# A change to a kernel

A Trainium2 kernel in Tile. Each change is traced through the code before it is run; then its result is given, and at the end why.

## The reference

~~~python
import numpy as np
def setup_inputs():
    batch, seq, dim = 32, 1024, 2048
    return {
        "grad_output": np.random.randn(batch, seq, dim).astype(np.float32),
    }
def reference(grad_output: np.ndarray) -> np.ndarray:
    return np.sum(grad_output, axis=(0, 1)).astype(np.float32)
import numpy as _np_drawn
_drawn = setup_inputs
def setup_inputs():
    _np_drawn.random.seed(23049383)
    return _drawn()
~~~

## The kernel

This version passes the check below.

~~~python
from contextlib import ExitStack
import concourse.bass as bass
import concourse.tile as tile
from concourse import mybir
from concourse._compat import with_exitstack
P = 128
ROWS = 8
RING = 3
GROUPS = 4
RIGHT = 512
@with_exitstack
def kernel_body(
    ctx: ExitStack,
    tc: tile.TileContext,
    grad_output: bass.AP,
    out: bass.AP,
):
    nc = tc.nc
    fp32 = mybir.dt.float32
    D = out.shape[-1]
    flat = grad_output.rearrange("b s d -> (b s) d")
    R = flat.shape[0]
    assert R % (P * ROWS) == 0
    n_tiles = R // (P * ROWS)
    left = D - RIGHT
    lw, rw = left // GROUPS, RIGHT // GROUPS
    G = P // GROUPS
    io = ctx.enter_context(tc.tile_pool(name="io", bufs=RING))
    const = ctx.enter_context(tc.tile_pool(name="const", bufs=1))
    psum = ctx.enter_context(
        tc.tile_pool(name="psum", bufs=1, space=bass.MemoryType.PSUM)
    )
    ones = const.tile([P, G], fp32)
    nc.vector.memset(ones[:], 1.0)
    accl = psum.tile([P, 512], fp32, tag="accl", name="accl")
    accr = psum.tile([P, 512], fp32, tag="accr", name="accr")
    resl = const.tile([P, lw], fp32)
    resr = const.tile([P, rw], fp32)
    n_rows = (n_tiles - 1) + ROWS
    seen = {"l": 0, "r": 0}
    def add_left(row):
        seen["l"] += 1
        for g in range(GROUPS):
            nc.tensor.matmul(
                accl[g * G : (g + 1) * G, :lw],
                lhsT=ones[:],
                rhs=row[:, g * lw : (g + 1) * lw],
                start=seen["l"] == 1,
                stop=seen["l"] == n_rows,
                tile_position=(0, g * G),
            )
    def add_right(row):
        seen["r"] += 1
        for g in range(GROUPS):
            nc.tensor.matmul(
                accr[g * G : (g + 1) * G, :rw],
                lhsT=ones[:],
                rhs=row[:, left + g * rw : left + (g + 1) * rw],
                start=seen["r"] == 1,
                stop=seen["r"] == n_rows,
                tile_position=(0, g * G),
            )
    for i in range(n_tiles - 1):
        T = io.tile([P, ROWS * D], fp32, tag="T", name=f"t{i}")
        src = flat[i * P * ROWS : (i + 1) * P * ROWS].rearrange(
            "(p m) d -> p (m d)", p=P
        )
        nc.sync.dma_start(out=T[:], in_=src)
        m = ROWS // 2
        while m >= 1:
            nc.vector.tensor_tensor(
                out=T[:, : m * D],
                in0=T[:, : m * D],
                in1=T[:, m * D : 2 * m * D],
                op=mybir.AluOpType.add,
            )
            m //= 2
        add_left(T[:, :D])
        add_right(T[:, :D])
    T = io.tile([P, ROWS * D], fp32, tag="T", name="tail")
    base = (n_tiles - 1) * P * ROWS
    for r in range(ROWS):
        src = flat[base + r * P : base + (r + 1) * P]
        row = T[:, r * D : (r + 1) * D]
        if r < ROWS - 1:
            nc.sync.dma_start(out=row, in_=src)
        else:
            nc.sync.dma_start(out=row[:, :left], in_=src[:, :left])
            nc.sync.dma_start(out=row[:, left:], in_=src[:, left:])
        add_left(row)
        add_right(row)
    nc.scalar.copy(out=resl[:], in_=accl[:, :lw])
    nc.scalar.dma_start(
        out=out[:left].rearrange("(g w) -> g w", g=GROUPS), in_=resl[::G, :]
    )
    nc.vector.tensor_copy(out=resr[:], in_=accr[:, :rw])
    nc.sync.dma_start(
        out=out[left:].rearrange("(g w) -> g w", g=GROUPS), in_=resr[::G, :]
    )
_INS = ['grad_output']
_OUTS = [((2048,), 'float32')]
def kernel(**inputs):
    import numpy as _np
    import concourse.bacc as _bacc
    import concourse.tile as _tile
    from concourse import mybir as _mybir
    from concourse.bass_utils import run_bass_kernel_spmd as _run
    nc = _bacc.Bacc("TRN2", target_bir_lowering=False, num_devices=1)
    arrays, args = {}, []
    for name in _INS:
        a = _np.ascontiguousarray(inputs[name])
        if a.dtype.kind in "iu":
            a = a.astype(_np.int64)
        arrays[f"in_{name}_dram"] = a
        args.append(nc.dram_tensor(f"in_{name}_dram", a.shape, _mybir.dt.from_np(a.dtype), kind="ExternalInput").ap())
    for i, (shape, dtype) in enumerate(_OUTS):
        dt = _mybir.dt.from_np(_np.dtype(dtype))
        args.append(nc.dram_tensor(f"out_{i}_dram", shape, dt, kind="ExternalOutput").ap())
    with _tile.TileContext(nc) as tc:
        kernel_body(tc, *args)
    r = _run(nc, [arrays], core_ids=[0])
    got = tuple(r.results[0][f"out_{i}_dram"] for i in range(len(_OUTS)))
    return got[0]
~~~

## The check

Each version is built for the chip and then run in the instruction-level simulator with its race detector on. The run must end, and the outputs must be finite and agree with the reference within bounds. A version can fail by a data race, a semaphore race, a deadlock, NaN or inf, wrong values, a read of memory that it has not written, or a refusal by the build. The simulator fills memory that was never written with NaN and refuses most reads of bytes that still belong to an earlier tile. Tile gives a tile its slot at its first write; tiles of one tag take their slots in the order in which the code first writes them, while other ready work may be reordered; a deadlock over slots is found when the kernel is built.

## Change 1, to the kernel above

~~~diff
--- before.py
+++ after.py
@@ -6,8 +6,10 @@
 P = 128
 ROWS = 8
 RING = 3
+KEEP = 2
 GROUPS = 4
 RIGHT = 512
+FILL = 24
 @with_exitstack
 def kernel_body(
     ctx: ExitStack,
@@ -21,82 +23,142 @@
     flat = grad_output.rearrange("b s d -> (b s) d")
     R = flat.shape[0]
     assert R % (P * ROWS) == 0
-    n_tiles = R // (P * ROWS)
+    n_bulk = R // (P * ROWS) - 1
     left = D - RIGHT
     lw, rw = left // GROUPS, RIGHT // GROUPS
     G = P // GROUPS
-    io = ctx.enter_context(tc.tile_pool(name="io", bufs=RING))
-    const = ctx.enter_context(tc.tile_pool(name="const", bufs=1))
+    W = ROWS * D
+    io = ctx.enter_context(tc.tile_pool(name="io", bufs=1))
     psum = ctx.enter_context(
         tc.tile_pool(name="psum", bufs=1, space=bass.MemoryType.PSUM)
     )
-    ones = const.tile([P, G], fp32)
-    nc.vector.memset(ones[:], 1.0)
-    accl = psum.tile([P, 512], fp32, tag="accl", name="accl")
-    accr = psum.tile([P, 512], fp32, tag="accr", name="accr")
-    resl = const.tile([P, lw], fp32)
-    resr = const.tile([P, rw], fp32)
-    n_rows = (n_tiles - 1) + ROWS
-    seen = {"l": 0, "r": 0}
-    def add_left(row):
-        seen["l"] += 1
+    ring = io.tile([P, RING * W], fp32, name="ring")
+    ones = io.tile([P, G], fp32, name="ones")
+    zero = io.tile([P, 512], fp32, name="zero")
+    resl = io.tile([P, lw], fp32, name="resl")
+    resr = io.tile([P, rw], fp32, name="resr")
+    accl = psum.tile([P, 512], fp32, name="accl")
+    accr = psum.tile([P, 512], fp32, name="accr")
+    full = [tc.alloc_semaphore(f"full{s}") for s in range(RING)]
+    tail = [tc.alloc_semaphore(f"tail{r}") for r in range(ROWS + 1)]
+    cons = tc.alloc_semaphore("cons")
+    folded = tc.alloc_semaphore("folded")
+    free = tc.alloc_semaphore("free")
+    summed = tc.alloc_semaphore("summed")
+    copied = tc.alloc_semaphore("copied")
+    stored = tc.alloc_semaphore("stored")
+    def add_left(row, start=False, stop=False):
         for g in range(GROUPS):
-            nc.tensor.matmul(
+            ins = nc.tensor.matmul(
                 accl[g * G : (g + 1) * G, :lw],
                 lhsT=ones[:],
                 rhs=row[:, g * lw : (g + 1) * lw],
-                start=seen["l"] == 1,
-                stop=seen["l"] == n_rows,
+                start=start,
+                stop=stop,
                 tile_position=(0, g * G),
+                skip_group_check=True,
             )
-    def add_right(row):
-        seen["r"] += 1
+        return ins
+    def add_right(row, start=False, stop=False):
         for g in range(GROUPS):
-            nc.tensor.matmul(
+            ins = nc.tensor.matmul(
                 accr[g * G : (g + 1) * G, :rw],
                 lhsT=ones[:],
                 rhs=row[:, left + g * rw : left + (g + 1) * rw],
-                start=seen["r"] == 1,
-                stop=seen["r"] == n_rows,
+                start=start,
+                stop=stop,
                 tile_position=(0, g * G),
+                skip_group_check=True,
             )
-    for i in range(n_tiles - 1):
-        T = io.tile([P, ROWS * D], fp32, tag="T", name=f"t{i}")
-        src = flat[i * P * ROWS : (i + 1) * P * ROWS].rearrange(
-            "(p m) d -> p (m d)", p=P
-        )
-        nc.sync.dma_start(out=T[:], in_=src)
-        m = ROWS // 2
-        while m >= 1:
-            nc.vector.tensor_tensor(
-                out=T[:, : m * D],
-                in0=T[:, : m * D],
-                in1=T[:, m * D : 2 * m * D],
-                op=mybir.AluOpType.add,
-            )
-            m //= 2
-        add_left(T[:, :D])
-        add_right(T[:, :D])
-    T = io.tile([P, ROWS * D], fp32, tag="T", name="tail")
-    base = (n_tiles - 1) * P * ROWS
-    for r in range(ROWS):
-        src = flat[base + r * P : base + (r + 1) * P]
-        row = T[:, r * D : (r + 1) * D]
-        if r < ROWS - 1:
-            nc.sync.dma_start(out=row, in_=src)
-        else:
-            nc.sync.dma_start(out=row[:, :left], in_=src[:, :left])
-            nc.sync.dma_start(out=row[:, left:], in_=src[:, left:])
+        return ins
+    def add_row(row, whole=True):
         add_left(row)
-        add_right(row)
-    nc.scalar.copy(out=resl[:], in_=accl[:, :lw])
-    nc.scalar.dma_start(
-        out=out[:left].rearrange("(g w) -> g w", g=GROUPS), in_=resl[::G, :]
-    )
-    nc.vector.tensor_copy(out=resr[:], in_=accr[:, :rw])
-    nc.sync.dma_start(
-        out=out[left:].rearrange("(g w) -> g w", g=GROUPS), in_=resr[::G, :]
-    )
+        return add_right(row)
+    with tc.tile_critical():
+        for i in range(n_bulk):
+            s = i % RING
+            if i >= RING:
+                nc.sync.wait_ge(free, i - RING + 1)
+            nc.sync.dma_start(
+                out=ring[:, s * W : (s + 1) * W],
+                in_=flat[i * P * ROWS : (i + 1) * P * ROWS].rearrange(
+                    "(p m) d -> p (m d)", p=P
+                ),
+            ).then_inc(full[s], 16)
+        s = n_bulk % RING
+        nc.sync.wait_ge(free, n_bulk - RING + 1)
+        base = n_bulk * P * ROWS
+        rows = [ring[:, s * W + r * D : s * W + (r + 1) * D] for r in range(ROWS)]
+        for r in range(ROWS):
+            src = flat[base + r * P : base + (r + 1) * P]
+            if r < ROWS - 1:
+                nc.sync.dma_start(out=rows[r], in_=src).then_inc(tail[r], 16)
+            else:
+                nc.sync.dma_start(out=rows[r][:, :left], in_=src[:, :left]).then_inc(
+                    tail[r], 16
+                )
+                nc.sync.dma_start(out=rows[r][:, left:], in_=src[:, left:]).then_inc(
+                    tail[r + 1], 16
+                )
+        nc.vector.memset(ones[:], 1.0)
+        nc.vector.memset(zero[:], 0.0).then_inc(cons, 1)
+        def fold(s):
+            nc.vector.wait_ge(full[s], 16).then_inc(full[s], -16)
+            m = ROWS // 2
+            while m >= KEEP:
+                if m < ROWS // 2:
+                    nc.vector.drain()
+                ins = nc.vector.tensor_tensor(
+                    out=ring[:, s * W : s * W + m * D],
+                    in0=ring[:, s * W : s * W + m * D],
+                    in1=ring[:, s * W + m * D : s * W + 2 * m * D],
+                    op=mybir.AluOpType.add,
+                )
+                m //= 2
+            ins.then_inc(folded, 1)
+        with nc.vector.Fori(0, n_bulk // RING):
+            for s in range(RING):
+                fold(s)
+        for i in range(n_bulk // RING * RING, n_bulk):
+            fold(i % RING)
+        nc.tensor.wait_ge(cons, 1)
+        for g in range(GROUPS):
+            nc.tensor.matmul(accl[g * G : (g + 1) * G, :lw], lhsT=ones[:], rhs=zero[:, :lw],
+                             start=True, stop=False, tile_position=(0, g * G), skip_group_check=True)
+        for g in range(GROUPS):
+            nc.tensor.matmul(accr[g * G : (g + 1) * G, :rw], lhsT=ones[:], rhs=zero[:, :rw],
+                             start=True, stop=False, tile_position=(0, g * G), skip_group_check=True)
+        def sum_fold(s):
+            nc.tensor.wait_ge(folded, 1).then_inc(folded, -1)
+            for r in range(KEEP):
+                ins = add_row(ring[:, s * W + r * D : s * W + (r + 1) * D])
+            ins.then_inc(free, 1)
+        with nc.tensor.Fori(0, n_bulk // RING):
+            for s in range(RING):
+                sum_fold(s)
+        for r in range(ROWS - 1):
+            nc.tensor.wait_ge(tail[r], 16)
+            add_row(rows[r])
+            if r == ROWS - 3:
+                for i in range(n_bulk // RING * RING, n_bulk):
+                    sum_fold(i % RING)
+        nc.tensor.wait_ge(tail[ROWS - 1], 16)
+        add_left(rows[ROWS - 1], stop=True).then_inc(summed, 1)
+        nc.tensor.wait_ge(tail[ROWS], 16)
+        add_right(rows[ROWS - 1], stop=True).then_inc(summed, 1)
+        nc.scalar.wait_ge(summed, 1)
+        nc.scalar.copy(out=resl[:], in_=accl[:, :lw]).then_inc(copied, 1)
+        nc.scalar.wait_ge(copied, 1)
+        nc.scalar.dma_start(
+            out=out[:left].rearrange("(g w) -> g w", g=GROUPS), in_=resl[::G, :]
+        ).then_inc(stored, 16)
+        nc.vector.wait_ge(summed, 2)
+        nc.vector.tensor_copy(out=resr[:], in_=accr[:, :rw]).then_inc(cons, 1)
+        nc.sync.wait_ge(cons, 2)
+        nc.sync.dma_start(
+            out=out[left:].rearrange("(g w) -> g w", g=GROUPS), in_=resr[::G, :]
+        ).then_inc(stored, 16)
+        nc.sync.wait_ge(stored, 32)
 _INS = ['grad_output']
 _OUTS = [((2048,), 'float32')]
 def kernel(**inputs):
~~~

### Trace

1. Hunks in order.
- Constants: `KEEP = 2`; `FILL = 24` is never used.
- `n_bulk` = 32768/1024 − 1 = 31, `W` = 16384. One SBUF pool with `bufs=1` holds `ring`, `ones`, `zero`, `resl`, `resr`; PSUM holds `accl`, `accr`.
- Hand semaphores: `full[0..2]`, `tail[0..8]`, `cons`, `folded`, `free`, `summed`, `copied`, `stored`.
- `add_left`/`add_right` take explicit flags and return the last matmul.
- All work moves into `tc.tile_critical()`, so every wait that Tile generated between these instructions is gone, among them load before fold, fold before matmul, matmul before reload, memset before matmul, copy before store.
- SP: bulk loads into slot `i % 3`, then tail rows. DVE: memsets, two-level fold in a `Fori`. PE: zero seeding, `sum_fold` in a `Fori`, tail rows. Then evacuation and stores.

2. Space, in bytes per partition: ring 3·16384·4 = 196608, ones 128, zero 2048, resl 1536, resr 512; total 200832 = 196.1 KiB. The usable size is about 208 KiB, so nearly 12 KiB remain. PSUM takes two banks.

3. SP loads and `free`. Trips 0–2 fill slots 0–2 without a wait. Trip 3 waits `free >= 1`, trip 15 (slot 0) waits 13, trip 30 (slot 0) waits 28. `free` rises once per `sum_fold`, on the last matmul of the tile, and is never lowered. Value k means tiles 0..k−1 are summed, since matmuls finish in program order (the Trainium skill, "TensorE: Matmul & The Clock Gate"). Trip 30 overwrites tile 27 and needs 28: exact. The DVE accesses of tile 27 precede `folded`, which precedes those matmuls. The tail uses slot 31 % 3 = 1, last held by tile 28, and waits `free >= 29`: exact. PE's loop of 10·3 = 30 tiles supplies up to 30 before any tail wait, so SP cannot stall for ever.

4. `full[s]`. One DMA per slot is in flight. `nc.vector.wait_ge(full[s], 16).then_inc(full[s], -16)` returns it to 0. Can load i+3 increment before the decrement for tile i? The chain is decrement, fold i, `folded`, PE, `free`, SP wait, DMA issue. The decrement comes first on every schedule, and each wait sees exactly one DMA's 16.

5. The fold. m = 4: rows 0–3 += rows 4–7; drain; m = 2: rows 0–1 += rows 2–3; m = 1 < `KEEP` ends the loop. The drain orders the same-engine read after write. The m = 2 instruction carries `folded`, and it follows the drain, so both are complete at the increment. `sum_fold` reads rows 0 and 1, which together hold all eight. The next fold touches another slot. Tile 30 is folded after the loop in slot 0, which agrees with the load.

6. The memsets. `nc.vector.memset(ones[:], 1.0)` carries no increment; only `memset(zero...)` raises `cons`. PE waits `cons >= 1` and reads both. Does the completion of the second imply the first? The Trainium skill, "PSUM — Partial Sum Buffer", states that the VectorE queue is strict FIFO and that an engine-attached increment fires on completion. An in-order pipe finishing the `zero` write has passed the `ones` write. That supports order, though completion order for VectorE is not stated outright; a residual risk of a reported race on `ones` stays.

7. `folded`, a counter raised by DVE and lowered by PE: `nc.tensor.wait_ge(folded, 1).then_inc(folded, -1)`.
- Start: slots 0–2 load freely. DVE folds tile 0: value 1. DVE then folds tile 1 as soon as `full[1]` is 16; nothing makes it wait for PE's decrement for tile 0.
- So increment number 2 and decrement number 1 are unordered: the value runs 1, 0, 1 or 1, 2, 1.
- Middle: fold 16 waits only on load 16, which needs `free >= 14`, i.e. decrement 14 (tile 13). Its increment, number 17, is unordered with the waits and decrements for tiles 14 and 15.
- Last: tile 30's token is taken after tail row 5.
- By counting, the k-th wait passes only after k increments, which come in order from one engine, so the data is ready on any schedule. But the wait for tile 0 at threshold 1 is not ordered with the increment for tile 1, and the wait for tile 1 passes on a value formed by an increment and a decrement from two engines with no edge between them. Unlike `full[s]`, no line closes this. It fits the description of an increment not ordered with a wait. An increment unordered with a wait also exists for the monotone `free`, where it is harmless; the difference here is the non-monotone value.

8. PSUM accumulation. Each seeding matmul has `start=True` and writes zeros to one quadrant, `g*32`, of its own bank; the clear covers only that quadrant. All later matmuls add. Rows added: 31·2 folded rows plus 8 tail rows; the order of tile 30 after tail row 5 changes only rounding. `zero[:, :384]` and `zero[:, :128]` are inside the written 512 columns. `tail[7]` covers the left 1536 columns of row 7 and `tail[8]` the right 512, matching the two waits. Values are right.

9. Evacuation. ScalarE waits `summed >= 1`, set on the last `accl` matmul; PE afterwards writes only `accr`, another bank. The second increment follows the first on PE, so `accl` is final whichever is seen. VectorE waits 2 and reads `accr`, apart from ScalarE's bank. The ACT store waits `copied`. SP waits `cons >= 2`: memset plus `tensor_copy`, both needed. `stored >= 32` needs both stores in full, and they write disjoint parts of `out`.

10. Build. Whether the build accepts `Fori`, `alloc_semaphore`, `skip_group_check` and an increment of −16 attached to a wait is left unjudged. Eighteen semaphores fit among 256. Counts balance on all engines, so no hang follows.

11. Weighing. Data accesses are ordered, apart from the small doubt on `ones`, and the sums are complete. The only open ordering is on `folded`: an up-and-down counter whose increments run up to three tiles ahead of the decrements, from the first two tiles onward. Its counting is sound: each token stands for one finished fold in order, and every access it guards is ready at the k-th pass. A semaphore race report there is the leading fault if any, and it is possible rather than certain, because no schedule lets a wait pass before its fold. The riskiest new access is PE's read of slot rows 0–1, closed by `ins.then_inc(folded, 1)` with the matching wait; the reload is closed by `nc.sync.wait_ge(free, i - RING + 1)`. The forecast is a narrow pass, with a semaphore race as the next most likely result.

Verdict before the run: it passes the check (chance of passing: 50 in 100).

### Result

The version passed the check.

## Why change 1 passed

A near version failed with a data race:

~~~text
RaceCondition: Single-core race (core 0)
READ(ring_61) without proper synchronization with prior op WRITE(ring_61) which is DVE instruction #3, but this READ is only synchronized with DVE instructions through #0.
Prior Instruction I-147 : DVE TensorTensor out=[dt.float32@ring_61_set:[[49152, 128], [1, 8192]]] in=[dt.float32@ring_61_set:[[49152, 128], [1, 8192]], dt.float32@ring_61_set+8192:[[49152, 128], [1, 8192]]] op=AluOpType.add 
Current Instruction I-148 : DVE TensorTensor out=[dt.float32@ring_61_set:[[49152, 128], [1, 4096]]] in=[dt.float32@ring_61_set:[[49152, 128], [1, 4096]], dt.float32@ring_61_set+4096:[[49152, 128], [1, 4096]]] op=AluOpType.add  update:S[folded]++1
~~~

From that version to this one:

~~~diff
--- before.py
+++ after.py
@@ -107,4 +107,6 @@
             m = ROWS // 2
             while m >= KEEP:
+                if m < ROWS // 2:
+                    nc.vector.drain()
                 ins = nc.vector.tensor_tensor(
                     out=ring[:, s * W : s * W + m * D],
@@ -121,5 +123,4 @@
             fold(i % RING)
         nc.tensor.wait_ge(cons, 1)
-        add_left(zero, start=True) if False else None
         for g in range(GROUPS):
             nc.tensor.matmul(accl[g * G : (g + 1) * G, :lw], lhsT=ones[:], rhs=zero[:, :lw],
~~~

The fragile place is `fold`. Inside `tc.tile_critical()` synchronization is by hand, and the m = 2 add reads what the m = 4 add just wrote on the same engine. `if m < ROWS // 2: nc.vector.drain()` stands between them.

The near version lacked those two lines, and its message names this pair. The only other differing line, `add_left(zero, start=True) if False else None`, never calls `add_left`. I-147 writes 8192 elements (4·2048) of `ring_61`. I-148 reads 4096 elements (2·2048) at offsets 0 and +4096, both inside that range, and carries `update:S[folded]++1`.

The rule comes from the message: a VectorE read must be synchronized with an earlier VectorE write of the same bytes, and program order is not enough. The Trainium skill, "VectorE: DVE Perf Modes", agrees: the automatic pipeline flush after each op does not make a same-engine read after write safe. It names a semaphore, an intervening op or strict ordering as remedies, not an explicit drain. The Trainium skill, "PSUM — Partial Sum Buffer", states that a drain instruction waits for the engine to go fully idle.

The original kernel had a like chain of `tensor_tensor` adds, one level longer (down to m = 1), without a drain; there Tile generated the waits. Slot reuse holds through `wait_ge(free, i - RING + 1)`, and the tail's wait of 29 covers tile 28 in slot 1. Chip behaviour: not run.

The trace in hindsight. Step 5 decided it: "The drain orders the same-engine read after write", the pair in the near version's message. Steps 3 and 4 closed slot reuse.

Step 7 suspected `folded`, and step 6 the `ones` memset without an increment. Both stand in the version that passed, and the checker reported neither. The original kernel has no `folded`; it has the same `ones` memset, but there Tile generated the wait. Step 7's own count had shown that no wait passes before its fold, yet the doubt was weighed as heavily as the pass. Step 6 rested on an inference about VectorE completion order, which stays open for the chip. Step 10 left `Fori`, `skip_group_check` and the −16 increment unjudged; the build accepted them.

To carry over. When a chain of in-place VectorE adds moves into `tc.tile_critical()`, check each consecutive pair in which the second reads what the first wrote for an explicit drain or semaphore wait, because program order on one engine does not order that read.
